# A change to a kernel

A Trainium2 kernel in Tile. Each change is traced through the code before it is run; then its result is given, and at the end why.

## The inputs

From the reference program:

~~~python
D_MODEL = 1024
BATCH = 1
SEQ = 512
DEPTH = 2
N_META = 16
N_MIXERS = 2
EXPAND = 2
D_INNER = EXPAND * D_MODEL
RMS_EPS = 1e-6
N_RWKV_LAYERS = (DEPTH + 1) // 2
N_MLA_LAYERS = DEPTH // 2
RWKV_HEAD = 64
RWKV_HEADS = D_INNER // RWKV_HEAD
DECAY_LORA = 64
AAA_LORA = 64
RWKV_WIDTHS = (D_INNER, D_INNER, D_INNER, D_INNER, DECAY_LORA, AAA_LORA)
N_LERP = len(RWKV_WIDTHS)
RWKV_IN = sum(RWKV_WIDTHS)
GN_EPS = 64e-5
MLA_HEADS = 16
QK_NOPE = 128
QK_ROPE = 64
V_HEAD = 128
Q_LORA = 512
KV_LORA = 256
MLA_IN = Q_LORA + KV_LORA + QK_ROPE + D_INNER
ROPE_THETA = 10000.0
Q_BLOCK = 128
kernel_name = "hybrid_rwkv7_mla_meta_sandwich"
_drawn_inputs = setup_inputs
def setup_inputs(seed: int = 0) -> dict:
    key = jax.random.key(seed)
    ks = jax.random.split(key, 24)
    f32 = jnp.float32
    nrm = lambda k, shape, s: jax.random.normal(k, shape, f32) * s
    NR, NM = N_RWKV_LAYERS, N_MLA_LAYERS
    return {
        "x": nrm(ks[0], (BATCH, SEQ, D_MODEL), 1.0),
        "meta_tokens": nrm(ks[1], (N_META, D_MODEL), 1.0),
        "norm_pre": 1.0 + nrm(ks[2], (DEPTH, D_MODEL), 0.02),
        "norm_post": 1.0 + nrm(ks[3], (DEPTH, D_MODEL), 0.02),
        "rwkv_mu": jax.random.uniform(ks[4], (NR, N_LERP, D_MODEL), f32),
        "rwkv_w_in": nrm(ks[5], (NR, D_MODEL, RWKV_IN), D_MODEL ** -0.5),
        "rwkv_w0": -2.0 + nrm(ks[6], (NR, D_INNER), 0.5),
        "rwkv_w2": nrm(ks[7], (NR, DECAY_LORA, D_INNER), 0.5 * DECAY_LORA ** -0.5),
        "rwkv_a0": nrm(ks[8], (NR, D_INNER), 0.1),
        "rwkv_a2": nrm(ks[9], (NR, AAA_LORA, D_INNER), 0.5 * AAA_LORA ** -0.5),
        "rwkv_k_k": 0.85 + nrm(ks[10], (NR, D_INNER), 0.05),
        "rwkv_k_a": 1.0 + nrm(ks[11], (NR, D_INNER), 0.05),
        "rwkv_r_k": nrm(ks[12], (NR, D_INNER), 0.1),
        "rwkv_ln_w": 1.0 + nrm(ks[13], (NR, D_INNER), 0.02),
        "rwkv_ln_b": nrm(ks[14], (NR, D_INNER), 0.02),
        "rwkv_w_out": nrm(ks[15], (NR, D_INNER, D_MODEL), D_INNER ** -0.5),
        "mla_w_in": nrm(ks[16], (NM, D_MODEL, MLA_IN), D_MODEL ** -0.5),
        "mla_q_norm": 1.0 + nrm(ks[17], (NM, Q_LORA), 0.02),
        "mla_w_q_up": nrm(ks[18], (NM, Q_LORA, MLA_HEADS * (QK_NOPE + QK_ROPE)), Q_LORA ** -0.5),
        "mla_kv_norm": 1.0 + nrm(ks[19], (NM, KV_LORA), 0.02),
        "mla_w_kv_up": nrm(ks[20], (NM, KV_LORA, MLA_HEADS * (QK_NOPE + V_HEAD)), KV_LORA ** -0.5),
        "mla_w_out": nrm(ks[21], (NM, D_INNER, D_MODEL), D_INNER ** -0.5),
    }
def setup_inputs(seed=0):
    import zlib
    import numpy as np
    out = dict(_drawn_inputs(seed))
    spreads = {}
    factors = {'rwkv_k_k': 3.247,
     'rwkv_ln_w': 2.969,
     'mla_q_norm': 5.321,
     'mla_kv_norm': 3.479,
     'rwkv_ln_b': 3.634}
    for name, (base, spread) in spreads.items():
        noise = np.random.default_rng([zlib.crc32(name.encode()), seed]).standard_normal(out[name].shape)
        drawn = base * np.exp(spread * noise) if base else spread * noise
        out[name] = __import__('jax').numpy.asarray(drawn.astype(out[name].dtype))
    for name, factor in factors.items():
        out[name] = (out[name] * factor).astype(out[name].dtype)
    return out
~~~

## The kernel

This version passes the check below. Parts that the changes do not touch are left out, as marked.

~~~python
from contextlib import ExitStack
import concourse.bass as bass
import concourse.tile as tile
from concourse import mybir
F32 = mybir.dt.float32
F32R = mybir.dt.float32r
F16 = mybir.dt.float16
AF = mybir.ActivationFunctionType
ALU = mybir.AluOpType
PSUM = bass.MemoryType.PSUM
D = 1024
DI = 2048
T = 528
NM = 16
KT = 8
NP = 16
HT = 264
# ... lines 18 to 20 left out
class Par:
# ... lines 22 to 24 left out
    def add(cls, name, w):
# ... lines 26 to 32 left out
):
    Par.add(_n, _w)
class Places:
    prior = {}
    def __init__(self, pool, bufs):
        self.pool, self.bufs, self.rings = pool, bufs, {}
    def tile(self, shape, dt, name, tag=None):
        t = self.pool.tile(list(shape), dt, name=name, tag=tag or name)
        ring = self.rings.setdefault(tag or name, [])
        if len(ring) >= self.bufs:
            Places.prior[t.tensor.name] = ring[-self.bufs]
        ring.append(t.tensor.name)
        return t
class K:
# ... lines 47 to 52 left out
    def pool(self, name, bufs, space=None, ctx=None):
        kw = {} if space is None else {"space": space}
        return Places((ctx or self.ctx).enter_context(self.tc.tile_pool(name=name, bufs=bufs, **kw)), bufs)
    def consts(self):
# ... lines 57 to 59 left out
        self.ones, self.ident, self.center = (cp.tile([128, 128], F32, name=n) for n in ("ones", "ident", "center"))
# ... lines 61 to 64 left out
        for i, (name, x) in enumerate((("eps_gn", GN_EPS), ("one", 1.0), ("eps_rms", RMS_EPS))):
# ... lines 66 to 68 left out
    def load(self, nc):
        nc.sync.dma_start(self.par, self.a["par"])
        yield
        nc.sync.dma_start(self.ident, self.a["cst"][:, 0:128])
# ... lines 73 to 76 left out
        nc.vector.tensor_scalar(self.omka, self.par[:, o : o + w], -1.0, 1.0, ALU.mult, ALU.add)
        nc.vector.tensor_copy(self.bones, self.center)
        nc.vector.scalar_tensor_tensor(self.center, self.center, -1.0 / 64, self.ident, ALU.mult, ALU.add)
# ... lines 80 to 83 left out
    def split(self, hi, lo, x):
        nc = self.nc
        nc.scalar.activation(hi, x, AF.Copy)
        nc.vector.tensor_tensor(lo, x, hi, ALU.subtract)
HALVES = ((0, HT), (HT, T))
class Later:
    def __init__(self, flow, name):
        self.flow, self.name = flow, name
    def __getattr__(self, method):
        def note(*args, **kw):
            self.flow.note(self.name, method, args, kw)
# ... lines 95 to 101 stand in the diff
        self.tensor, self.vector, self.scalar = Later(self, "tensor"), Later(self, "vector"), Later(self, "scalar")
        self.gpsimd, self.sync = Later(self, "gpsimd"), Later(self, "sync")
        self.step = []
        self.free = {"tensor": 0.6, "vector": 0.6, "scalar": 0.6, "gpsimd": 0.6, "sync": 0.18}
        self.ready = {}
        self.ring, self.before, self.closed, self.read = {}, {}, {}, {}
# ... lines 108 to 110 left out
        self.events = set()
        self.waiting, self.done = [], False
        self.cut = {}
    def psum(self, pool, shape, name, tag, bufs):
        t = pool.tile(list(shape), F32, name=name, tag=tag)
        r = self.ring.setdefault(tag, [])
        if len(r) >= bufs:
            self.before[t.tensor.name] = r[len(r) - bufs]
        r.append(t.tensor.name)
        return t
    def note(self, eng, method, args, kw):
        aps = [x for x in list(args) + list(kw.values()) if isinstance(x, bass.AP)]
        if not aps:
            self.step.append(Op(eng, (method, args, kw), 1.3, set(), set(), set(), set()))
# ... lines 125 to 132 left out
        if eng == "tensor" and self.step and self.step[-1].eng == "tensor":
            op = self.step[-1]
            op.calls.append(call)
# ... lines 136 to 139 left out
        else:
            self.step.append(Op(eng, call, cost, outs, set(names), {x.tensor.name for x in ins if x.space == PSUM}, banks))
    def later(self, stage):
        self.waiting.append(stage)
    def takers(self):
        while True:
# ... lines 146 to 148 left out
            yield from self.waiting.pop(0)
    def keys(self, x):
        name = x.tensor.name
        cut = self.cut.get(name)
        if cut is None:
# ... lines 154 to 156 left out
        return [(name, i) for i in range(2) if (o < cut, e >= cut)[i]]
    def event(self, key):
        self.step[-1].events.append(key) if self.step else self.events.add(key)
    def last(self, t):
        self.step[-1].closes.append(t.tensor.name)
    def until(self, *keys):
        return lambda: all(k in self.events for k in keys)
# ... lines 164 to 226 left out
    def issue(self, step, i, t):
        op = step.pop(i)
# ... lines 229 to 258 left out
        if op.events:
            if step:
                step[-1].events += op.events
            else:
                self.events.update(op.events)
    def hungry(self, t):
        i = int(t / self.TICK)
        need = 1.05 * self.BUSY - self.columns.get(i, 0)
        rate = 2.2e3 if self.columns.get(i - 1, 0) >= self.BUSY else 1.15e3
        spare = (i + 1) * self.TICK - t - need / rate
        return need > 0 and -0.2 < spare < self.SPARE
    def run(self, stages):
        stages = [[g, None, None] for g in stages]
        while True:
            best, known = None, len(self.events)
            for i, s in enumerate(stages):
# ... lines 275 to 292 left out
                    if s[1] is None:
                        continue
                for j in range(len(s[1])):
# ... lines 296 to 303 stand in the diff
                continue
            if best is None:
                assert all(s[0] is None and s[1] is None for s in stages), [
# ... lines 307 to 312 left out
class Op:
    def __init__(self, eng, call, cost, outs, ins, reads, banks):
        self.eng, self.calls, self.cost, self.outs, self.ins, self.reads, self.banks = eng, [call], cost, outs, ins, reads, banks
        self.events, self.closes = [], []
        self.wide = eng == "tensor" and cost[0][2] >= 256
def bc(m, n):
    return m.unsqueeze(1).to_broadcast([m.shape[0], n, m.shape[1]])
def chunks(t):
    return t[:, NM:T].rearrange("p (c t) -> p c t", t=64), t[:, 0:NM]
H0, H1 = slice(0, 64), slice(64, 128)
class Layer0:
    def __init__(self, g, cx, flow, feed):
# ... lines 325 to 332 left out
        self.st = {}
        nc = g.nc
        self.masks = m = self.l[1].tile([128, 10, 64], F16, name="masks", tag="masks")
        self.mI, self.mS = m[:, 0, :], m[:, 1, :]
        self.mL = [m[:, 2 + i, :] for i in range(6)]
        self.mQ, self.id16 = m[:, 8, :], m[:, 9, :]
    def tl(self, bufs, shape, tag, dt=F32):
        return self.l[bufs].tile(list(shape), dt, name=self.g.nm(tag), tag=tag)
    def psum(self, tag, cols, bufs):
        return self.flow.psum(self.g.banks[tag], (128, cols), self.g.nm(tag), tag, bufs)
    def one(self):
        return self.psum("pw", 512, 4)
# ... lines 345 to 347 left out
    def headsum(self, x, high, low, eng):
# ... lines 349 to 351 left out
        eng.tensor_tensor(lo, x, hi, ALU.subtract)
        yield
        out = [(q, v, slice(b, e)) for (q, v), (b, e) in zip(self.two(), HALVES)]
# ... lines 355 to 365 left out
            yield
            nc.vector.tensor_copy(self.masks[:, 5 * i : 5 * i + 5], raw.rearrange("p (m t) -> p m t", t=64))
            yield
# ... lines 369 to 377 stand in the diff
            xs.append(wide[2 * k + 1][:, 0:T])
            nc.sync.dma_start(xs[k], a["xt"][k])
            nc.vector.memset(self.u[k][:, 0:1], 0.0)
# ... lines 381 to 383 left out
        self.dx = xs
        self.place()
        part = [tl(1, (128, T), "P"), tl(1, (128, T), "gx")]
        nc.scalar.preload_act_table_set(EXP_LN)
        for k in range(KT):
            if k < 2:
                nc.scalar.activation(part[k], xs[k], AF.Square)
            else:
                sq = tl(1, (128, T), ("c", "a")[k % 2])
                nc.scalar.activation(sq, xs[k], AF.Square)
                yield
                (nc.gpsimd if k in (3, 5) else nc.vector).tensor_tensor(part[k % 2], part[k % 2], sq, ALU.add)
# ... lines 396 to 408 left out
        for k in range(KT):
# ... lines 410 to 412 left out
            nc.gpsimd.tensor_tensor(self.dx[k], u[:, :T], u[:, 1:], ALU.subtract)
            nc.event(("u", k))
            yield
        self.places += [self.spare, tl(1, (128, T), "ysq", F32R)]
        nc.event("u")
        yield
# ... lines 419 to 429 stand in the diff
        late = {1: ("lora", 4), 0: ("lora", 5)}
        pools = {4: g.xkp, 5: g.xrp, 1: g.xkp, 0: g.xrp}
        yield self.flow.until("norm")
        for c in (2, 4, 5, 3, 1, 0):
            if c in late:
                yield self.flow.until(late[c])
            for k in range(lane, KT, 2):
                yield self.flow.until("u" if k == KT - 1 else ("u", k))
                xc = tl(1, (128, T), ("sq", "inv")[lane])
                nc.vector.scalar_tensor_tensor(xc, self.dx[k], g.p(f"mu{c}", k), self.u[k][:, 1:], ALU.mult, ALU.add)
                yield
                if c == 3:
                    h, l = tl(2, (128, T), "k", F32R), tl(2, (128, T), "r", F32R)
                    nc.scalar.activation(h, xc, AF.Copy)
                    nc.vector.tensor_tensor(l, xc, h, ALU.subtract)
# ... lines 445 to 448 left out
                if c == 2:
                    h, l = self.places[2 * k], self.places[2 * k + 1]
# ... lines 451 to 453 left out
                nc.vector.tensor_tensor(l, xc, h, ALU.subtract)
# ... lines 455 to 457 left out
        nc.event(("lerps", lane))
        yield
    def order(self):
        o = [("v", j) for j in range(NP)]
        i, j, n = ORDER
        s = o[:i] + [("lora", 4)] + o[i:j] + [("lora", 5)] + o[j:n]
# ... lines 464 to 467 left out
    def units(self):
        base = {"v": 32, "k": 16, "r": 0, "g": 48, "lora": 60}
        o = self.order()
        for x, i in [(x, i) for i in range(2) for x in o[:3]] + [(x, i) for x in o[3:] for i in range(2)]:
            self.feed.add((x, i), self.g.a["wr"][base[x[0]] + x[1]][:, 512 * i : 512 * i + 512], 3)
        self.feed.third([u[0] for u in self.feed.units[0][:AHEAD]], lambda: self.tl(1, (128, 512), "X1"))
    def gemm(self):
        o, flow = self.order(), self.flow
        yield self.flow.until(("x", 2, 0))
        yield from self.multiply(o[:3], ("pg", "pw", "pw"))
        for n, x in enumerate(o[3:]):
            kind, j = x
            early = kind == "lora" or n % 2 and (kind == "v" or kind == "g" and ("within", NP - 1, 1) in flow.events and (j < 10 or ("finish", NP - 1) in flow.events))
# ... lines 481 to 485 left out
    def multiply(self, group, where):
        g, nc, flow = self.g, self.nc, self.flow
        outs = []
        for w in where:
            outs.append(self.two(w))
# ... lines 491 to 520 left out
    def out_k(self, p, out):
        if p >= 2:
            yield self.flow.until(("prepare", p - 2))
        o = self.st.setdefault(p, {})["k"] = self.tl(2, (128, T), "k")
        self.evacuate(o, out)
        yield
    def out_r(self, p, out):
        o = self.st[p]["r"] = self.tl(2, (128, T), "r")
# ... lines 529 to 531 left out
    def out_lora(self, c, out):
        nc, tl = self.nc, self.tl
        full = tl(1, (128, T), "P")
# ... lines 535 to 538 left out
        st = self.lora[c]
        nc.vector.tensor_copy(st[H0], hi[H0])
        nc.vector.tensor_tensor(st[H1], full[H1], hi[H1], ALU.subtract)
        nc.event(("lora", c))
        yield
    def decays(self, lane):
        g, nc, tl, flow = self.g, self.nc, self.tl, self.flow
        if lane == 0:
            m = self.rmask = tl(1, (128, 9 * 64), "X0", F16)[:, 0:T]
# ... lines 548 to 554 stand in the diff
            return t
        raw = read(lane)
        yield flow.until(("lora", 4), ("lora", 5), ("lerps", 0), ("lerps", 1))
        for j in range(lane, NP, 2):
            whi, wlo = (tl(1, (128, 256), t, F32R) for t in names[1:3])
            nc.scalar.activation(whi, raw, AF.Copy)
            nc.vector.tensor_tensor(wlo, raw, whi, ALU.subtract)
# ... lines 562 to 565 left out
            for i, (c, name) in enumerate(((4, "w0"), (5, "a0"))):
                out = self.two()
                ws = slice(i * 128, (i + 1) * 128)
# ... lines 569 to 575 stand in the diff
                    o = tl(2, (128, T), "o")
                    nc.vector.tensor_tensor_scan(o, self.rmask, s, 0.0, ALU.mult, ALU.add)
                    s = o
                nc.sync.dma_start((g.d_c, g.d_a)[i][j], s)
                yield
        if lane:
# ... lines 582 to 598 left out
    def out_g(self, p, out):
        g, nc, tl = self.g, self.nc, self.tl
        if p < 8:
            x, s = (g.xrp.tile([128, T], F32, name=g.nm("gx"), tag=f"x{z}{p}") for z in "hl")
        else:
            x = tl(1, (128, T), ("sq", "inv")[p % 2])
        self.evacuate(x, out)
# ... lines 606 to 612 stand in the diff
        yield
        nc.scalar.activation(s, s, AF.Exp, scale=-1.0)
        (nc.gpsimd if p < 8 else nc.vector).tensor_tensor(s, s, x, ALU.mult)
        self.later.append((p, s))
        nc.event(("silu", p))
        yield
    def gate(self):
        g, nc, tl = self.g, self.nc, self.tl
        ys = []
        yield self.flow.until(("prepare", NP - 1))
        for p in range(NP):
            for i in range(len(ys) + p, min(p + 2, NP)):
                yield self.flow.until(("finish", i))
                ys.append(tl(2, (128, T), "k"))
# ... lines 627 to 629 left out
            _, s = self.later.pop(0)
            y = ys.pop(0)
# ... lines 632 to 641 left out
            nc.vector.tensor_tensor(l, y, h, ALU.subtract)
            if p < 8 or p >= NP - 2:
                nc.event(("Y", p))
# ... lines 645 to 650 left out
    def place_y(self, p):
        g = self.g
        pool, k = (g.xrp, p) if p < 8 else (g.xkp, p - 8)
        g.Y[p] = [pool.tile([128, T], F32R, name=g.nm("y"), tag=f"x{z}{k}") for z in "hl"]
        return g.Y[p]
    def reload(self):
        g, nc = self.g, self.nc
        for p in range(8, NP - 2):
# ... lines 659 to 661 left out
            nc.event(("Y", p))
            yield
    def prepare(self):
        g, nc, tl = self.g, self.nc, self.tl
        yield self.flow.until(("lerps", 0), ("lerps", 1), "decays2")
        for p in range(NP):
            c = tl(1, (128, T), "c")
            at = tl(1, (128, T), "a")
# ... lines 670 to 679 stand in the diff
            k, r = s["k"], s["r"]
            sq = tl(1, (128, T), "sq")
            nc.scalar.activation(sq, k, AF.Square, scale=g.p("k_k", p))
            yield
            sums = yield from self.headsum(sq, "inv", "P", nc.gpsimd)
            inv = tl(1, (128, T), "inv")
            for q, v, ts in sums:
                nc.vector.tensor_scalar(inv[:, ts], v, 1e-24, None, ALU.max)
                nc.last(q)
            yield
            nc.scalar.activation(inv, inv, AF.Ln)
            nc.scalar.activation(inv, inv, AF.Exp, scale=-0.5)
            yield
            P = tl(1, (128, 9, 65), "P")
            nc.gpsimd.memset(P[:, :, 0:1], 1.0)
            cm, c0 = chunks(c)
            nc.scalar.activation(P[:, 1:9, 1:65], cm, AF.Exp, scale=-KAPPA)
            nc.scalar.activation(P[:, 0, 1 : NM + 1], c0, AF.Exp, scale=-KAPPA)
# ... lines 698 to 700 left out
            PC = s["PC"] = tl(4, (128, 9), "PC")
            nc.gpsimd.tensor_copy(PC[:, 0:1], P[:, 0, NM : NM + 1])
            nc.gpsimd.tensor_copy(PC[:, 1:9].unsqueeze(2), P[:, 1:9, 64:65])
            yield
            tmp = tl(1, (128, T), "sq")
            nc.gpsimd.tensor_scalar(tmp, at, g.p("k_a", p), g.omka[:, p : p + 1], ALU.mult, ALU.add)
# ... lines 707 to 711 left out
            kk = inv
            nc.vector.scalar_tensor_tensor(kk, k, g.p("k_k", p), inv, ALU.mult, ALU.mult)
            if p >= 1:
                yield self.flow.until(("sides", p - 1), ("products", p - 1))
            if p == 2:
                yield self.flow.until(("v", NP - 1))
# ... lines 718 to 730 stand in the diff
                    nc.vector.tensor_tensor(KB[hs, 1:9, z, :], xm[hs], ym[hs], ALU.mult)
                    nc.gpsimd.tensor_tensor(KB[hs, 0, z, 0:NM], x0[hs], y0[hs], ALU.mult)
                    yield
            xm, x0 = chunks(kk)
            for hs, z, eng in ((H0, 0, nc.vector), (H1, 1, nc.gpsimd)):
                eng.tensor_tensor(ALR[hs, 1:9, z, :], xm[hs], P[hs, 1:9, 0:64], ALU.mult)
# ... lines 737 to 746 stand in the diff
            yield
            for q, v, ts in (yield from self.headsum(r, "P", "inv", nc.gpsimd)):
                nc.vector.tensor_tensor(r[:, ts], v, vx[:, ts], ALU.mult)
                nc.last(q)
            nc.sync.dma_start(g.d_b[p], r)
            nc.event(("prepare", p))
            yield
    def within(self):
        for p in range(NP):
# ... lines 756 to 763 stand in the diff
    def sides(self):
        for p in range(NP):
            yield self.flow.until(("prepared", p))
            if p == 1:
                yield self.flow.until(("v", NP - 1))
            if p >= 2:
                yield self.flow.until(("recur", p - 2))
            yield from self.side(p)
    def blocks(self):
# ... lines 773 to 780 left out
        self.Lb = self.tl(1, (128, 9, 128), "Lb", F16)
        nc.gpsimd.memset(self.Lb, 0.0)
# ... lines 783 to 785 left out
        for lv in range(4):
            nc.gpsimd.memset(self.X[lv], 0.0)
            for hs in (H0, H1):
# ... lines 789 to 794 stand in the diff
            yield from self.blocks()
            for n in ("Tm", "Mh", "Q"):
                setattr(self, n, self.tl(1, (128, 9, 64), n, F16))
            for t in (self.Tm, self.Mh, self.Q):
                flow.cut[t.tensor.name] = CUT * 64
            for t in (self.Mb, self.Qb, self.Lb, *self.X):
                flow.cut[t.tensor.name] = CUT * 128
            flow.cut[self.Xs.tensor.name] = CUT * 32
            flow.events.add("blocks")
        yield flow.until("blocks")
        for p in range(NP):
            yield flow.until(("products", p))
            yield from self.inverse(p, lane)
    def products(self, p):
        g, nc, tl = self.g, self.nc, self.tl
# ... lines 810 to 822 stand in the diff
            qs = [self.one() for _ in range(2)]
# ... lines 824 to 830 stand in the diff
                    nc.vector.tensor_tensor(dst, src, bc(m, 4), ALU.mult)
                    if n == 2:
                        nc.last(qs[i])
                    yield
        gm = []
# ... lines 836 to 842 stand in the diff
                nc.vector.tensor_tensor(dst, src.rearrange("p c t -> p (c t)"), m[:, 0:NM], ALU.mult)
            nc.last(q)
# ... lines 845 to 851 stand in the diff
        s = self.st[p]
        KB, vx = s["KB"], s["vx"]
        SV = s["SV"] = tl(2, (128, 9, 2, 64), "SV")
        KBt = s["KBt"] = tl(2, (128, 9, 128), "KBt")
        nc.gpsimd.memset(SV[H0, 0, 0, :], 0.0)
        nc.gpsimd.memset(SV[H1, 0, 1, :], 0.0)
        def swap(out, t0):
            for hs, other in ((H0, H1), (H1, H0)):
# ... lines 860 to 869 stand in the diff
        qv = q.rearrange("p (c t) -> p c t", t=64)
        for c in range(8):
            swap(qv[:, c, :], NM + 64 * c)
            if c % 4 == 3:
                yield
        nc.scalar.activation(SV[H0, 1:9, 1, :], qv[H0], AF.Copy)
# ... lines 876 to 883 stand in the diff
                nc.tensor.transpose(qv[:, i, :], KB[:, c + i + 1].rearrange("p s t -> p (s t)"), g.ident)
            yield
            nc.scalar.activation(KBt[:, c + 1 : c + 5, :], qv, AF.Copy)
            nc.last(q)
            yield
        nc.event(("sides", p))
        yield
    def inverse(self, p, lane):
# ... lines 892 to 904 stand in the diff
            nc.vector.tensor_tensor(Qb[hs, :, hs], Mb[hs, :, hs], bc(self.mQ[hs], nn), ALU.mult)
        yield
        def product(rhs, *lhs, n=64):
            q = self.one()
            qv = q[:, 0 : nn * n].rearrange("p (c t) -> p c t", t=n)
            for ci in range(nn):
                for i, l in enumerate(lhs):
                    nc.tensor.matmul(qv[:, ci, :], l[:, ci, :], rhs(ci), start=(i == 0), stop=(i == len(lhs) - 1))
            return q, qv
        def half(v, b, i):
            return v.rearrange("p (c o b) -> p c o b", o=2, b=b)[:, :, i, :]
        flat = lambda t: t.rearrange("p c t -> p (c t)")
        I = self.id16
        q, v = product(lambda ci: I, Mb)
        nc.vector.tensor_tensor(Tm, v, bc(self.mL[0], nn), ALU.mult)
        nc.last(q)
        yield
        for lv in range(1, 6):
            b = 1 << lv
            x = self.Xs[:, c0:c1]
            x4 = x.rearrange("p c (g b) -> p c g b", b=b)
            m = half(self.mL[lv], b, 0)
            q, v = product(lambda ci: half(Tm[:, ci, :], b, 0), Mb, n=32)
            nc.vector.tensor_tensor(x4, v.rearrange("p c (g b) -> p c g b", b=b),
                                    m.unsqueeze(1).to_broadcast([128, nn, 32 // b, b]), ALU.mult)
            nc.last(q)
            if lv < 5:
                X = self.X[lv - 1][:, c0:c1]
                for hs in (H0, H1):
                    nc.scalar.activation(X[hs, :, hs].rearrange("p c (g o b) -> p c g o b", o=2, b=b)[:, :, :, 0, :], x4[hs], AF.Copy)
            yield
            q, v = product(lambda ci: x[:, ci, :], Qb, n=32)
            nc.scalar.activation(half(flat(Tm), b, 0), v.rearrange("p c (g b) -> p (c g) b", b=b), AF.Copy)
# ... lines 938 to 941 left out
            q, v = product(lambda ci: half(Qb[:, ci, :], b, 1), X)
            nc.scalar.activation(half(flat(Qb), b, 1), v.rearrange("p c (g b) -> p (c g) b", b=b), AF.Copy)
# ... lines 944 to 947 left out
        q, v = product(lambda ci: Tm[:, ci, :], Mb, Lb)
        yield
        for hs in (H0, H1):
            nc.scalar.activation(Tb[hs, :, hs], Tm[hs], AF.Copy)
        for hs in (H0, H1):
            nc.vector.tensor_tensor(Eb[hs, :, hs], bc(self.id16[hs], nn), v[hs], ALU.subtract)
        nc.last(q)
        yield
        q, v = product(lambda ci: I, Tb)
# ... lines 957 to 965 stand in the diff
    def chunk(self, p, ci, small, xs, y, taken):
        nc, tl = self.nc, self.tl
        s = self.st[p]
        ALR, SV, KBt, MR = (s[x] for x in ("ALR", "SV", "KBt", "MR"))
        PC = s["PC"][:, ci : ci + 1]
        n = NM if ci == 0 else 64
        heads = ((H0, 0), (H1, 1))
# ... lines 973 to 978 stand in the diff
        nc.vector.tensor_copy(xs[H0], own(x, 0))
        nc.scalar.activation(xs[H1], own(x, 1), AF.Copy)
        if ci < 8:
# ... lines 982 to 999 stand in the diff
        yield
        if ci < 8:
            x = small()[:, 0:128]
# ... lines 1003 to 1012 stand in the diff
        taken(v)
        nc.event(("chunk", p, ci))
        yield
    def recur(self):
        nc, tl = self.nc, self.tl
        for p in range(NP):
            yield self.flow.until(("chunk", p, 0))
            Y = self.st[p]["Y"]
            small = lambda: self.psum("pc", 512, 1)
            for cs in ((1, 2, 3, 4), (5, 6, 7)):
                yp = self.psum("py", 512, 1)
                for i, ci in enumerate(cs):
                    if ci == CUT:
                        yield self.flow.until(("within", p, 1))
                    def taken(y):
                        if ci == cs[-1]:
                            n = 64 * len(cs)
                            t0 = NM + 64 * (cs[0] - 1)
                            yv = yp[:, 0 : 2 * n].rearrange("p (c s t) -> p c s t", s=2, t=64)
                            for h, hs in enumerate((H0, H1)):
                                nc.scalar.activation(Y[hs, t0 : t0 + n].rearrange("p (c t) -> p c t", t=64), yv[hs, :, h, :], AF.Copy)
                            nc.last(yp)
                    yield from self.chunk(p, ci, small, tl(2, (128, 64), "xs"), lambda: yp[:, 128 * i : 128 * i + 128], taken)
    def ends(self, ci):
        nc, tl, flow = self.nc, self.tl, self.flow
        for p in range(NP):
            if ci == 0:
                yield flow.until(("within", p, 0), ("sides", p), ("v", NP - 1))
                if p >= 2:
                    yield flow.until(("finish", p - 2))
                self.st[p]["Y"] = tl(2, (128, T), "Y")
            else:
                yield flow.until(("chunk", p, 7))
            Y = self.st[p]["Y"]
            def taken(y):
                n = 64 if ci else NM
                for h, hs in enumerate((H0, H1)):
                    v = y[hs, h * n : h * n + n]
                    if ci == 0:
                        nc.scalar.activation(Y[hs, 0:NM], v, AF.Copy)
                    else:
                        nc.vector.tensor_tensor(Y[hs, T - 64 :], Y[hs, T - 64 :], v, ALU.add)
                if ci:
                    nc.event(("recur", p))
                nc.last(y)
            yield from self.chunk(p, ci, self.one, tl(2, (128, 64), "xs"), lambda: self.one()[:, 0 : 128 if ci else 2 * NM], taken)
    def finish(self):
        g, nc, tl = self.g, self.nc, self.tl
        for p in range(NP):
            yield self.flow.until(("prepare", p))
            yield self.flow.until(("recur", p))
            Y = self.st[p]["Y"]
            sq = tl(1, (128, T), "ysq")
            nc.scalar.activation(sq, Y, AF.Square)
            yield
            rs = None
            for q, v, ts in (yield from self.headsum(sq, "bvl", "gx", nc.gpsimd)):
                if rs is None:
                    rs = tl(1, (128, T), "ysq")
                    bv = tl(1, (128, T), "bvl")
# ... lines 1073 to 1078 left out
            nc.vector.scalar_tensor_tensor(Y, Y, g.p("ln_w", p), rs, ALU.mult, ALU.mult)
            yield
            nc.vector.scalar_tensor_tensor(Y, Y, g.p("ln_b", p), bv, ALU.add, ALU.add)
            nc.sync.dma_start(g.d_yr[p], Y)
            nc.event(("finish", p))
            del self.st[p]
            yield
        nc.event("finished")
    def stages(self):
# ... lines 1088 to 1090 left out
        return [self.finish(), self.recur(), self.ends(8), self.ends(0), self.sides(), self.invert(0), self.invert(1), self.within(), self.prepare(), self.tables(), self.norm(),
                self.lerps(0), self.lerps(1), self.decays(0), self.decays(1)], [self.gate(), self.regate(), self.reload()]
WRAW = 2
AHEAD = 36
ORDER = (5, 6, 14)
CUT = 4
EXP_LN = "natural_log_exp_and_others"
EXP_TANH = "exp_and_others"
class Feed:
    def __init__(self, g, flow, ctx):
        self.g, self.nc, self.flow = g, flow, flow
        self.units, self.raw, self.W = ([], []), {}, {}
        self.held, self.next, self.spare = {}, [0, 0], {}
# ... lines 1104 to 1106 left out
    def add(self, key, src, slots, base=0):
# ... lines 1108 to 1111 left out
        self.units[z].append((key, src, n, self.held.get(n)))
        self.held[n] = key
    def load(self, z):
        nc, flow, units = self.nc, self.flow, self.units[z]
        if z:
            yield flow.until("heads")
        held, n = {}, 0
        yield flow.until("x")
        for u, src, _, _ in units:
# ... lines 1121 to 1123 left out
                raw = lambda: self.rawp[z].tile([128, 512], F32, name=self.g.nm("wraw"), tag="wraw")
            else:
                raw, *events = place
                yield flow.until(*events)
# ... lines 1128 to 1137 left out
    def split(self, z):
        nc, flow = self.nc, self.flow
        for u, _, n, before in self.units[z]:
# ... lines 1141 to 1145 left out
            raw = self.raw.pop(u)
            hi, lo = (self.pools[n].tile([128, 512], F32R, name=self.g.nm("w"), tag=f"w{z}{n}")[:, 0 : raw.shape[1]] for z in "hl")
            nc.scalar.activation(hi, raw, AF.Copy)
            nc.gpsimd.tensor_tensor(lo, raw, hi, ALU.subtract)
# ... lines 1150 to 1153 left out
class Layer1:
# ... lines 1155 to 1163 left out
    def switch(self, cx):
        g, nc, flow = self.g, self.nc, self.flow
        yield flow.until("gemm0", "gated", "finished")
# ... lines 1167 to 1179 left out
        nc.vector.tensor_copy(self.id16, g.ident)
# ... lines 1181 to 1194 left out
        g.wide.close()
# ... lines 1196 to 1203 left out
        nc.event("heads")
# ... lines 1205 to 1218 left out
    def units(self):
        a, add = self.g.a, self.feed.add
        for i in range(4):
            for j in range(3):
                add((("o", j), i), a["wo0"][j, i], 3)
        for j in range(3, KT):
            for i in range(4):
                add((("o", j), i), a["wo0"][j, i], WOUT)
# ... lines 1227 to 1229 left out
        place = lambda: self.tp.tile([128, 512], F32, name=self.g.nm("wraw"), tag="wraw")
# ... lines 1231 to 1254 left out
        nc, flow = self.nc, self.flow
# ... lines 1256 to 1275 left out
    def gemm(self):
        g, nc, flow = self.g, self.nc, self.flow
        Y = g.Y
# ... lines 1279 to 1287 left out
        g.wide = ExitStack()
# ... lines 1289 to 1347 left out
    def out_o(self, j, out):
# ... lines 1349 to 1357 left out
        else:
            sq = self.tp.tile([128, T], F32, name=self.g.nm("sq"), tag=f"sq{j % 2}")
# ... lines 1360 to 1363 left out
    def out_half(self, j, h, out):
# ... lines 1365 to 1369 left out
        sq = self.tp.tile([128, HT], F32, name=self.g.nm("sqh"), tag=f"sqh{j}{h}")
# ... lines 1371 to 1381 left out
    def chain(self, h):
        g, nc, flow = self.g, self.nc, self.flow
# ... lines 1384 to 1396 left out
        for j in range(KT):
# ... lines 1398 to 1401 left out
            sq = self.tp.tile([128, HT], F32, name=g.nm("sqn"), tag=f"sqn{h}{j % 2}")
# ... lines 1403 to 1426 left out
    def latent_kv(self):
        g, nc, flow = self.g, self.nc, self.flow
        yield flow.until("latents")
        raw, sq = [self.sg(8 + j) for j in range(2)], [self.sg(2 + j) for j in range(2)]
# ... lines 1431 to 1463 left out
        g, nc, flow = self.g, self.nc, self.flow
# ... lines 1465 to 1483 left out
    def latent_q(self):
        g, nc, flow = self.g, self.nc, self.flow
        raw, sq = [], []
# ... lines 1487 to 1521 left out
        nc, flow = self.nc, self.flow
# ... lines 1523 to 1554 left out
        nc, flow = self.nc, self.flow
# ... lines 1556 to 1569 left out
        nc, flow = self.nc, self.flow
# ... lines 1571 to 1582 left out
        nc, flow = self.nc, self.flow
# ... lines 1584 to 1594 left out
        nc, flow = self.nc, self.flow
# ... lines 1596 to 1616 left out
        nc, flow = self.nc, self.flow
# ... lines 1618 to 1626 left out
        nc, flow = self.nc, self.flow
# ... lines 1628 to 1638 left out
        g, nc, flow = self.g, self.nc, self.flow
        self.P = {}
# ... lines 1641 to 1670 left out
                p = self.P[h, i] = self.hp.tile([128, n], F32, name=g.nm("P"), tag=f"P{i}{z}")
# ... lines 1672 to 1678 left out
    def values(self):
        g, nc, flow = self.g, self.nc, self.flow
        for h in range(NP):
# ... lines 1682 to 1708 left out
            for kt in range(1, 5):
                cs = slice(128 * (kt - 1), 512)
# ... lines 1711 to 1723 left out
        g, nc, flow = self.g, self.nc, self.flow
# ... lines 1725 to 1740 left out
        g, nc, flow = self.g, self.nc, self.flow
# ... lines 1742 to 1751 left out
    def out_p(self, j, q):
        g, nc, flow = self.g, self.nc, self.flow
        yield flow.until("parts")
        m = self.m[j] = self.sg(j)[:, 0:512]
        nc.scalar.activation(m, q, AF.Copy, scale=g.p("norm_post1", j))
# ... lines 1757 to 1760 left out
        else:
            sq = self.qk.tile([128, 512], F32, name=g.nm("sq"), tag="kh")
# ... lines 1763 to 1766 left out
    def out_p_half(self, h, q):
# ... lines 1768 to 1771 left out
        sq = self.sums[8, h] = self.qk.tile([128, 256], F32, name=g.nm("sq"), tag="kl")
# ... lines 1773 to 1780 left out
        g, nc, flow = self.g, self.nc, self.flow
# ... lines 1782 to 1811 left out
        g.Y = {}
        flow = Flow(g.nc)
# ... lines 1814 to 1845 left out
def trig():
# ... lines 1847 to 1849 left out
    inv = np.exp(f(-math.log(10000.0)) * np.arange(32, dtype=f) / f(32))
# ... lines 1851 to 1885 left out
    tiles = lambda b, n: b + np.arange(n * 128).reshape(n, 128)
# ... lines 1887 to 1912 left out
~~~

## The check

Each version is built for the chip and then run in the instruction-level simulator with its race detector on. The run must end, and the outputs must be finite and agree with the reference within bounds. A version can fail by a data race, a semaphore race, a deadlock, NaN or inf, wrong values, a read of memory that it has not written, or a refusal by the build. The simulator fills memory that was never written with NaN and refuses most reads of bytes that still belong to an earlier tile. Tile gives a tile its slot at its first write; tiles of one tag take their slots in the order in which the code first writes them, while other ready work may be reordered; a deadlock over slots is found when the kernel is built.

## Change 1, to the kernel above

~~~diff
--- before.py
+++ after.py
@@ -95,7 +95,7 @@
         return note
 class Flow:
     TICK, BUSY = 10.24 / 3, 3060
-    SLACK = 0.0
+    SLACK, DEFER = 0.05, 0.12
     AHEAD, SPARE = 0.25, 0.35
     def __init__(self, nc):
         self.real = nc
@@ -296,8 +296,8 @@
                     t = self.start(s[1], j)
                     if t is None:
                         continue
-                    if s[1][j].wide and self.hungry(t):
-                        t -= self.AHEAD
+                    if s[1][j].wide:
+                        t += -self.AHEAD if self.hungry(t) else 0.0 if "finished" in self.events else self.DEFER
                     if best is None or t < best[0] - (self.SLACK if i > best[1] else -self.SLACK):
                         best = (t, i, j)
             if best is None and len(self.events) > known:
@@ -369,9 +369,9 @@
     def norm(self):
         g, nc, a, tl = self.g, self.nc, self.g.a, self.tl
         wide = []
-        for bufs, tag, n in ((2, "SV", 2), (2, "KBt", 2), (2, "MR", 2), (1, "KB", 2), (3, "ALR", 4), (3, "ALR", 4)):
-            t = tl(bufs, (128, 576 * n), tag)
-            wide += [t[:, 576 * i : 576 * i + 576] for i in range(n)]
+        for bufs, tag, n in ((2, "SV", 2), (2, "KBt", 2), (3, "MR", 2), (1, "KB", 2), (3, "ALR", 3), (3, "ALR", 3), (1, "vx", 1), (1, "M", 1)):
+            t = tl(bufs, (128, 576 * n if n > 1 else T + 1), tag)
+            wide += [t[:, 576 * i : 576 * i + T + 1] for i in range(n)]
         xs, self.u = [], []
         for k in range(KT):
             self.u.append(wide[2 * k][:, 0 : T + 1])
@@ -419,11 +419,11 @@
     def place(self):
         tl, R = self.tl, F32R
         wide = []
-        for bufs, tag, n in ((2, "SV", 2), (2, "KBt", 2), (2, "MR", 2), (3, "ALR", 4), (2, "Qf", 2), (2, "Qf", 2)):
+        for bufs, tag, n in ((2, "SV", 2), (2, "KBt", 2), (3, "MR", 2), (3, "MR", 2), (3, "ALR", 3), (2, "Qd", 2), (2, "Qd", 2)):
             t = tl(bufs, (128, 576 * n), tag, R)
             wide += [t[:, 576 * i : 576 * i + T] for i in range(n)]
-        self.lora = {4: wide.pop(10), 5: wide.pop(10)}
-        self.places = wide + [tl(1, (128, T), "bvl", R), tl(2, (128, T), "Y", R)]
+        self.lora = {4: wide.pop(11), 5: wide.pop(11)}
+        self.places = wide + [tl(2, (128, T), "Y", R)]
         self.spare = tl(2, (128, T), "Y", R)
     def lerps(self, lane):
         g, nc, tl = self.g, self.nc, self.tl
@@ -548,7 +548,7 @@
             nc.gpsimd.memset(m, 1.0)
             nc.gpsimd.memset(m[:, 0:1], 0.0)
             nc.gpsimd.memset(m[:, NM:T].rearrange("p (c t) -> p c t", t=64)[:, :, 0:1], 0.0)
-        names = (("Tm", "Q", "Lb", "P"), ("Mh", "c", "a", "KB"))[lane]
+        names = (("Tm", "Q", "Lb", "P", "sq"), ("Mh", "c", "a", "KB", "inv"))[lane]
         def read(j):
             t = tl(1, (128, 256), names[0])
             nc.sync.dma_start(t, g.a["w2a2"][j])
@@ -569,7 +569,7 @@
                 for (q, o), (b, e) in zip(out, HALVES):
                     nc.tensor.matmul(o, whi[:, ws], self.lora[c][:, b:e], start=True, stop=False)
                     nc.tensor.matmul(o, wlo[:, ws], self.lora[c][:, b:e], start=False, stop=True)
-                s = tl(*((1, (128, T), names[3]), (2, (128, T), "vx"))[i])
+                s = tl(1, (128, T), names[3 + i])
                 self.evacuate(s, out, AF.Sigmoid, bias=g.p(name, j))
                 yield
                 if i == 0:
@@ -606,7 +606,7 @@
         yield
         if p >= 8:
             yield self.flow.until(("gate", p - 2) if p >= 10 else ("sides", NP - 1), ("prepare", NP - 1))
-            s = tl(2, (128, T), "vx")
+            s = tl(1, (128, T), ("vx", "KB")[p % 2])
         nc.scalar.activation(s, x, AF.Exp, scale=-1.0)
         yield
         nc.scalar.activation(s, s, AF.Ln, bias=g.one)
@@ -670,10 +670,10 @@
             nc.sync.dma_start(c, g.d_c[p])
             nc.sync.dma_start(at, g.d_a[p])
             yield
-            if p >= 2:
-                yield self.flow.until(("sides", p - 2))
+            if p >= 1:
+                yield self.flow.until(("sides", p - 1), ("prepare", p - 1))
             yield self.flow.until(("v", p))
-            vx = tl(2, (128, T), "vx")
+            vx = tl(1, (128, T), "vx")
             nc.sync.dma_start(vx, g.d_v[p])
             yield self.flow.until(("project", p))
             s = self.st[p]
@@ -718,13 +718,10 @@
             if p >= 3:
                 yield self.flow.until(("recur", p - 3))
             KB = s["KB"] = tl(1, (128, 9, 2, 64), "KB")
-            ALR = s["ALR"] = tl(3, (128, 9, 4, 64), "ALR")
+            ALR = s["ALR"] = tl(3, (128, 9, 3, 64), "ALR")
             nc.gpsimd.memset(KB[:, 0, :, NM:64], 0.0)
-            nc.gpsimd.memset(ALR[:, 0, 0:2, NM:64], 0.0)
-            yield
-            for hs, z in ((H0, 3), (H1, 2)):
-                nc.gpsimd.memset(ALR[hs, :, z, :], 0.0)
-                yield
+            nc.gpsimd.memset(ALR[:, 0, :, NM:64], 0.0)
+            yield
             for x, y, s0 in ((tmp, IP, 1), (kk, at, 0)):
                 (xm, x0), (ym, y0) = chunks(x), chunks(y)
                 for hs, z in ((H0, s0), (H1, 1 - s0)):
@@ -737,10 +734,9 @@
                 nc.gpsimd.tensor_tensor(ALR[hs, 0, z, 0:NM], x0[hs], P[hs, 0, 0:NM], ALU.mult)
                 yield
             xm, x0 = chunks(r)
-            for hs, z in ((H0, 2), (H1, 3)):
-                nc.vector.tensor_tensor(ALR[hs, 1:9, z, :], xm[hs], P[hs, 1:9, 1:65], ALU.mult)
-                nc.gpsimd.tensor_tensor(ALR[hs, 0, z, 0:NM], x0[hs], P[hs, 0, 1 : NM + 1], ALU.mult)
-                yield
+            nc.vector.tensor_tensor(ALR[:, 1:9, 2, :], xm, P[:, 1:9, 1:65], ALU.mult)
+            nc.gpsimd.tensor_tensor(ALR[:, 0, 2, 0:NM], x0, P[:, 0, 1 : NM + 1], ALU.mult)
+            yield
             s["vx"] = vx
             nc.vector.scalar_tensor_tensor(r, r, g.p("r_k", p), tmp, ALU.mult, ALU.mult)
             nc.event(("prepared", p))
@@ -756,8 +752,8 @@
             yield self.flow.until(("prepared", p))
             if p == 1:
                 yield self.flow.until(("v", NP - 1))
-            if p >= 2:
-                yield self.flow.until(("recur", p - 2))
+            if p >= 3:
+                yield self.flow.until(("recur", p - 3))
             yield from self.products(p)
             self.nc.event(("products", p))
             yield
@@ -789,6 +785,10 @@
                 nc.vector.tensor_copy(self.X[lv][hs, :, hs], bc(self.id16[hs], 9))
                 yield
         self.Xs = self.l[1].tile([128, 9, 32], F16, name="Xs", tag="Xs")
+        self.Qd, self.Sd = [], [self.tl(1, (128, 128), f"Sd{i}") for i in range(3)]
+        for t in self.Sd:
+            nc.gpsimd.memset(t, 0.0)
+        yield
     def invert(self, lane):
         flow = self.flow
         if lane == 0:
@@ -810,13 +810,11 @@
         s = self.st[p]
         KB, ALR, vx = s["KB"], s["ALR"], s["vx"]
         mI, mS = self.mI, self.mS
-        MR = s["MR"] = tl(2, (128, 9, 2, 64), "MR")
-        M = s["Qf"] = tl(2, (128, 9, 128), "Qf")
-        self.flow.cut[M.tensor.name] = CUT * 128
+        MR = s["MR"] = tl(3, (128, 9, 2, 64), "MR")
+        M = s["M"] = tl(1, (128, 9, 64), "M")
+        self.flow.cut[M.tensor.name] = CUT * 64
         nc.gpsimd.memset(MR[:, 0, :, NM:64], 0.0)
-        for hs, other in ((H0, H1), (H1, H0)):
-            nc.gpsimd.memset(M[hs, :, other], 0.0)
-            nc.gpsimd.memset(M[hs, 0, hs.start + NM : hs.stop], 0.0)
+        nc.gpsimd.memset(M[:, 0, NM:64], 0.0)
         flat = lambda t: t.rearrange("p s t -> p (s t)")
         for c0 in (1, 5):
             cs = slice(c0, c0 + 4)
@@ -824,7 +822,7 @@
             qv = [q.rearrange("p (c s t) -> p c s t", c=4, t=64) for q in qs]
             for j in range(4):
                 for i, hs in enumerate((H0, H1)):
-                    nc.tensor.matmul(qv[i][:, j, :, :], flat(KB[hs, c0 + j]), ALR[hs, c0 + j, i:4:2, :], start=True, stop=True)
+                    nc.tensor.matmul(qv[i][:, j, :, :], flat(KB[hs, c0 + j]), ALR[hs, c0 + j, i : 3 : 2 - i, :], start=True, stop=True)
             yield
             for i in range(2):
                 for n, (dst, src, m) in enumerate(self.masked(i, M, MR, ALR, cs, qv[i])):
@@ -836,7 +834,7 @@
         for i, hs in enumerate((H0, H1)):
             q = self.one()
             gm.append((q, q[:, 0 : 2 * NM].rearrange("p (s t) -> p s t", t=NM)))
-            nc.tensor.matmul(gm[i][1], flat(KB[hs, 0]), ALR[hs, 0, i:4:2, 0:NM], start=True, stop=True)
+            nc.tensor.matmul(gm[i][1], flat(KB[hs, 0]), ALR[hs, 0, i : 3 : 2 - i, 0:NM], start=True, stop=True)
         yield
         for i, (q, v) in enumerate(gm):
             for dst, src, m in self.masked(i, M, MR, ALR, 0, v.unsqueeze(1), NM):
@@ -845,7 +843,7 @@
         yield
     def masked(self, i, M, MR, ALR, cs, qv, n=64):
         hs, other = ((H0, H1), (H1, H0))[i]
-        return ((M[hs, cs, hs.start : hs.start + n], qv[hs, :, 0, :], self.mS[hs]), (MR[:, cs, i, 0:n], qv[:, :, 1, :], self.mI),
+        return ((M[hs, cs, 0:n], qv[hs, :, 0, :], self.mS[hs]), (MR[:, cs, i, 0:n], qv[:, :, 1, :], self.mI),
                 (ALR[other, cs, i, 0:n], qv[other, :, 0, :], self.mS[other]))
     def side(self, p):
         g, nc, tl = self.g, self.nc, self.tl
@@ -860,10 +858,8 @@
                 nc.tensor.matmul(out[other], vx[hs, t0 : t0 + 64], g.center[hs, hs], start=True, stop=True)
         q = self.one()
         swap(q[:, 0:64], 0)
-        nc.tensor.transpose(q[:, 128:256], KB[:, 0].rearrange("p s t -> p (s t)"), g.ident)
         nc.scalar.activation(SV[H0, 0, 1, :], q[H0, 0:64], AF.Copy)
         nc.scalar.activation(SV[H1, 0, 0, :], q[H1, 0:64], AF.Copy)
-        nc.scalar.activation(KBt[:, 0, :], q[:, 128:256], AF.Copy)
         nc.last(q)
         yield
         q = self.one()
@@ -876,8 +872,18 @@
         yield
         nc.scalar.activation(SV[H1, 1:9, 0, :], qv[H1], AF.Copy)
         nc.last(q)
-        yield
+        yield self.flow.until(("products", p))
+        PC = s["PC"]
         for c in (0, 4):
+            n = (slice(0, 5), slice(5, 9))[c // 4]
+            nc.gpsimd.tensor_tensor(KB[:, n], KB[:, n], PC[:, n].unsqueeze(2).unsqueeze(3).to_broadcast([128, n.stop - n.start, 2, 64]), ALU.mult)
+            yield
+            if c == 0:
+                q = self.one()
+                nc.tensor.transpose(q[:, 0:128], KB[:, 0].rearrange("p s t -> p (s t)"), g.ident)
+                nc.scalar.activation(KBt[:, 0, :], q[:, 0:128], AF.Copy)
+                nc.last(q)
+                yield
             q = self.one()
             qv = q.rearrange("p (c t) -> p c t", t=128)
             for i in range(4):
@@ -892,13 +898,12 @@
         nc = self.nc
         c0, c1 = ((0, CUT), (CUT, 9))[lane]
         nn = c1 - c0
-        M = self.st[p]["Qf"][:, c0:c1]
+        M = self.st[p]["M"][:, c0:c1]
         Mb, Qb, Lb, Mh, Tm, Q = (t[:, c0:c1] for t in (self.Mb, self.Qb, self.Lb, self.Mh, self.Tm, self.Q))
+        nc.scalar.activation(Mh, M, AF.Copy)
+        yield
         for hs in (H0, H1):
-            nc.scalar.activation(Mh[hs], M[hs, :, hs], AF.Copy)
-        yield
-        for hs in (H0, H1):
-            nc.gpsimd.tensor_tensor(Lb[hs, :, hs], M[hs, :, hs], Mh[hs], ALU.subtract)
+            nc.gpsimd.tensor_tensor(Lb[hs, :, hs], M[hs], Mh[hs], ALU.subtract)
             nc.vector.tensor_tensor(Mb[hs, :, hs], Mh[hs], bc(self.id16[hs], nn), ALU.add)
             yield
         for hs in (H0, H1):
@@ -957,9 +962,19 @@
         nc.scalar.activation(Q, v, AF.Copy)
         nc.last(q)
         yield
+        if p >= 2:
+            yield self.flow.until(("recur", p - 2))
+        if p == len(self.Qd):
+            t = self.tl(2, (128, 9, 128), "Qd")
+            self.flow.cut[t.tensor.name] = CUT * 128
+            self.Qd.append(t)
+            for hs, other in ((H0, H1), (H1, H0)):
+                nc.gpsimd.memset(t[hs, :, other], 0.0)
+            yield
+        Qd = self.st[p]["Qd"] = self.Qd[p % 2]
         q, v = product(lambda ci: Q[:, ci, :], Eb)
         for hs in (H0, H1):
-            nc.vector.scalar_tensor_tensor(M[hs, :, hs], v[hs], -1.0, Q[hs], ALU.mult, ALU.subtract)
+            nc.vector.scalar_tensor_tensor(Qd[hs, c0:c1, hs], v[hs], -1.0, Q[hs], ALU.mult, ALU.subtract)
         nc.last(q)
         nc.event(("within", p, lane))
         yield
@@ -973,6 +988,7 @@
         flat = lambda t: t.rearrange("p s t -> p (s t)")
         def own(x, h, n=64):
             return x[(H0, H1)[h], h * n : h * n + n]
+        state = lambda i: self.Sd[0 if i == 1 else 1 + i % 2]
         q = small()
         x = q[:, 0:128]
         nc.tensor.matmul(x, flat(ALR[:, ci, 0:2]), flat(SV[:, ci]), start=True, stop=True)
@@ -982,18 +998,15 @@
             nc.last(x)
         if ci:
             v = y() if ci < 8 else q[:, 128:256]
-            nc.tensor.matmul(v, flat(SV[:, ci]), flat(ALR[:, ci, 2:4]), start=True, stop=(ci == 8))
+            Sd = state(ci)
+            nc.tensor.matmul(v, Sd, ALR[:, ci, 2, :].unsqueeze(1).to_broadcast([128, 2, 64]), start=True, stop=(ci == 8))
             if ci == 8:
                 for hs, h in heads:
                     nc.scalar.activation(s["Y"][hs, T - 64 :], own(v, h), AF.Copy)
                 nc.last(q)
-            if ci < 8:
-                sd = tl(2, (128, 64), "sd")
-                for hs, h in heads:
-                    nc.gpsimd.tensor_tensor(sd[hs], SV[hs, ci, h, :], PC[hs].to_broadcast([64, 64]), ALU.mult)
         yield
         x = small()[:, 0:64]
-        nc.tensor.matmul(x, s["Qf"][:, ci, :], xs, start=True, stop=True)
+        nc.tensor.matmul(x, s["Qd"][:, ci, :], xs, start=True, stop=True)
         for hs, h in heads:
             nc.scalar.activation(SV[hs, ci, h, :], x[hs], AF.Copy)
         nc.last(x)
@@ -1003,10 +1016,12 @@
             nc.tensor.matmul(x, KBt[:, ci, :], flat(SV[:, ci]), start=True, stop=True)
             for hs, h in heads:
                 if ci:
-                    nc.vector.scalar_tensor_tensor(SV[hs, ci + 1, h, :], own(x, h), PC[hs], sd[hs], ALU.mult, ALU.add)
+                    nc.vector.scalar_tensor_tensor(SV[hs, ci + 1, h, :], Sd[hs, hs], PC[hs], own(x, h), ALU.mult, ALU.add)
                 else:
-                    nc.vector.tensor_scalar(SV[hs, ci + 1, h, :], own(x, h), PC[hs], None, ALU.mult)
+                    nc.vector.tensor_copy(SV[hs, 1, h, :], own(x, h))
             nc.last(x)
+            for hs, h in heads:
+                nc.gpsimd.tensor_copy(state(ci + 1)[hs, hs], SV[hs, ci + 1, h, :])
         if ci in (0, 8):
             v = y()
         nc.tensor.matmul(v, flat(SV[:, ci]), MR[:, ci, :, 0:n], start=(ci in (0, 8)), stop=True)
~~~

### Trace

1. The diff, hunk by hunk.
   - `Flow`: `SLACK` becomes 0.05, and `DEFER` is added to the start estimate of wide matmuls.
   - `norm` and `place`: the tags and counts of the borrowed wide tiles change.
   - `decays`: the second sigmoid goes to tags `sq`/`inv`. `out_g`: `s` goes to `vx`/`KB`.
   - `prepare`: `vx` has one slot, `ALR` has three columns, the waits change.
   - `within`: waits on `recur` p-3. `blocks`: three zeroed `Sd` tiles.
   - `products`/`masked`: `M` is [128, 9, 64], `MR` has three slots.
   - `side`: scales `KB` by `PC` before the transposes.
   - `inverse`: reads `M`, writes a `Qd` tile.
   - `chunk`: the state comes from `Sd`; `sd` is gone.

2. Scheduling. Does `DEFER` ever strand a step? It only changes the `t` that is compared; a lone candidate is still chosen. `nc.event("finished")` exists in `finish`. Closed.

3. `norm` counts. 2+2+2+2+3+3+1+1 = 16, as `2 * k + 1` up to 15 needs. Index 14 is `u[7]` in `vx`, shape 529, and `u` takes 0:529. Index 15 is `M`, also 529. In bounds.

4. `place` counts. 2+2+2+2+3+2+2 = 15. Indices 11 and 12 are the first `Qd` tile, and popping 11 twice takes both for `lora`. 13 remain, plus `Y`, `spare` and `ysq` makes 16. Rings: `MR` 1+2 = 3, `ALR` 2+1 = 3, `SV` 1+1, `KBt` 1+1, `Qd` 2. No ring is overrun before the lerps end.

5. Do later first users meet slots held for v? `products(0)` takes the `MR` slot from `norm`, free after the lerps. `products(1)` follows `("v", NP - 1)`. `Qd` for p=0 takes the lora slot, and p=1 follows `products(1)`. `prepare` at p=2 asks for `ALR` after `("v", NP - 1)`. No cycle there.

6. Space per partition: `MR` +4608, `ALR` -6912, `vx` about -2108, `M` +2304, `Sd` +1536, `sd` -512, `Qf` to `Qd` 0. The net is about -1084 bytes, so space shrinks.

7. `vx` with one slot. Could p be loaded while p-1 is read? The load follows `("sides", p - 1), ("prepare", p - 1)`, the last readers. `sides(0)` needs `products(0)`, which needs `prepared` 0, so there is no circle. In `out_g`, p=8 and 9 wait for `sides` 15 and `prepare` 15; p=10 waits for `gate` 8, the reader of the same tag.

8. `ALR` indices. `i : 3 : 2 - i` is 0,2 for i=0 and 1,2 for i=1. Rows `hs` of column 2 hold r*P for both heads. `memset(ALR[:, 0, :, NM:64])` covers all three columns, and `masked` fills the other halves of 0 and 1. All bytes have a writer.

9. `KB` scaling. Does `products` read it unscaled? `flow.until(("products", p))` stands before the multiply. Slices 0:5 and 5:9 match transposes 0, 1..4 and 5..8. `PC` broadcast is [128, 5, 2, 64] and all SBUF, legal for GpSimd. x then already carries `PC`, so `tensor_copy` for ci=0 and `Sd * PC + x` later equal the old sums. That instruction has one PSUM input; the Trainium skill's PSUM page permits at most one for VectorE.

10. State matmul. `Sd` is block diagonal, memset in `blocks`, so output rows `hs` equal head h's state times r in both column blocks; `own(v, h)` takes the right one. `MR` accumulates into the same region without `start`, as the skill's PSUM page describes.

11. `Sd` reuse. ci=0 writes `Sd[0]`, ci=1 `Sd[1]`, ci=2 `Sd[2]`, ci=7 `Sd[1]`. Can chunk (p,1) overwrite `Sd[1]` before chunk (p-1,8) reads it? The read is in chunk 8's first step; the write is in chunk (p,1)'s third, after two dependent round trips. No event orders them. Can chunk (p+1,0) overwrite `Sd[0]` before chunk (p,1) reads it? It waits for `within` p+1, which for p>=1 waits for `recur` p-1, and for `finish` p-1, several steps later than `recur`. Chunk (p,1) may start once chunk (p-1,7) and chunk (p,0) are issued. The margin lies in emission order; `start` is left out, so this stays a risk and not a finding.

12. `Qd`. `if p == len(self.Qd)`: p=0 appends (length 1), p=1 appends (2), p=2 equals 2 and appends a third, and so on to p=15. Yet `self.Qd[p % 2]` uses only tiles 0 and 1. Does the third take tile 0's slot under live use? A tile's release follows all its accessors, so the memset of the p=2 tile waits for the last use of tile 0, at p=14. Does anything wait for that memset? Its tile has no other accessor, and only later unused `Qd` tiles queue behind it. Other ready GpSimd work may go ahead, so the wait has no circle. Tiles 0 and 1 keep their zero off-diagonals, as only `[hs, c0:c1, hs]` is written after.

13. Reuse of `Qd[p % 2]`: `flow.until(("recur", p - 2))` precedes the write, so the readers of p-2 are already issued.

14. `M` with one slot. `products(p+1)` could be issued before `inverse(p)` reads `M(p)`. Its prepare waits for `sides(p)`, and `inverse(p)` reads `M` in its first two steps. A circle needs `inverse(p-1)` to lag a whole prepare round; the printed waits do not force that.

15. Weighing: counts, indices, algebra and space agree. The riskiest accesses are the shared `Sd` tiles, ordered only by step distance, and the surplus `Qd` tiles, whose memsets nothing awaits. A build deadlock over `Qd` slots is the main alternative. The forecast is a pass, with moderate confidence.

Verdict before the run: it passes the check (chance of passing: 57 in 100).

### Result

The version deadlocked.

~~~text
DeadlockException: Deadlock detected!
Tile Qd_1043_4649 (needed by I-4661, InstMemset from kernel.py::231) is waiting for a slot of tag 'Qd' of pool 'b2' (bufs=2); all of that tag's slots are held by Qd_771_3125, Qd_899_3873.
Tile wraw_1050_4688 (needed by I-4698, InstDMACopy from kernel.py::231) is waiting for a slot of tag 'wraw' of pool 'wraw' (bufs=2); all of that tag's slots are held by wraw_1021_4532, wraw_999_4411.
If the tiles on a line above must be live at the same time, raise bufs= for their tag or give some of them another tag.
  line 1923, in kernel: with tile.TileContext(nc) as tc:
~~~

## Trying a fix

Step 12 names this surplus tile but wrongly clears it. Qd_1043_4649 is likely p=2's; I-4661 is its memset. Holders Qd_771_3125 and Qd_899_3873, p=0's and p=1's, serve `self.Qd[p % 2]` to p=15. The wraw line is likely fallout. Making only two tiles supplies the cure.

~~~diff
--- before.py
+++ after.py
@@ -965,5 +965,5 @@
         if p >= 2:
             yield self.flow.until(("recur", p - 2))
-        if p == len(self.Qd):
+        if p == len(self.Qd) < 2:
             t = self.tl(2, (128, 9, 128), "Qd")
             self.flow.cut[t.tensor.name] = CUT * 128
~~~

Only p=0 and p=1 now request a `Qd` tile, so two slots serve two lasting tiles and no third waits. Later rounds write only the diagonal blocks, so the zeros stay. Space and all other counts are unchanged. The remaining risks were hidden by the build failure: the shared `Sd` tiles, ordered by step distance, and `M` with its single slot. They look smaller than the fault removed. Chance of passing: 84 in 100.

The patched version passed the check.

The run confirms that two tiles suffice; that the `wraw` line was fallout fits the pass but was not tested alone, and the patched version was not run on a chip. The patch cures the fault and gives up nothing: surplus tiles were never read. `blocks` could make the pair only after both `Qd` tiles of `place` are released, the one with the lora operands and the one with operands of v. "Only p=0 and p=1 now request a `Qd` tile" holds for `inverse` alone; `place` makes two as well.

## Why change 1 failed

The deciding rule is Tile's, shown by the message: a tag with two slots cannot take a third tile while both holders have uses to come, and even a tile that nothing reads needs a slot for its first write.

The holders' later uses stand after that write in the program and depend on GpSimd steps that also follow it, such as the `KB` scaling and the `Lb` subtract. Likely those stay behind the blocked memset, which closes the circle.

Before the change, `M = s["Qf"] = tl(2, (128, 9, 128), "Qf")` made a fresh tile for every p, used only for that p, and `within` waited for `recur` p-2. Each slot was thus given back before its next tile was due. The change made the tiles last across rounds but kept a request in every round.

On a chip. The build stops while the instructions are being ordered, so no program exists and nothing reaches a chip.

The trace in hindsight. Step 12 found the third tile and the release at p=14, then closed with "Other ready GpSimd work may go ahead, so the wait has no circle." That assumed without limit that work written after a blocked first write can pass it. Step 15 named this deadlock as the main alternative and still forecast a pass.

Step 14 miscounts: `inverse` reads `M` in its first three steps, not two, because the loop with the `Lb` subtract yields after each half. Step 10's sentence on `MR` holds for chunks 1 to 7 only: in chunk 8 the `MR` product goes to a fresh `y()` with `start` set, and `ends` adds it to `Y` on VectorE.

Step 11's `Sd` risk stands unchanged in the patched version, which passed. The counts of steps 3, 4 and 6 recount correctly.

To carry over. When a lazily filled list of tiles is indexed modulo its size, check that the condition which appends goes false at that size: a surplus tile whose first write needs a slot held by tiles with later uses can stop the build, even if nothing reads it.
